# A change to a kernel

A Trainium2 kernel in Tile. Each change is traced through the code before it is run; then its result is given, and at the end why.

## The inputs

From the reference program:

~~~python
D_MODEL = 1024
BATCH = 1
SEQ = 128
DEPTH = 1
DEC_BATCH = 1
DEC_SEQ = 512
PAST_LEN = 256
GRID_W = 64
HEAD_DIM = 64
MIX_A = D_MODEL // 2
MIX_B = D_MODEL // 4
MIX_C = D_MODEL - MIX_A - MIX_B
N_HEADS_A = MIX_A // (2 * HEAD_DIM)
KEY_DIM_B = HEAD_DIM
VAL_DIM_B = HEAD_DIM
N_HEADS_B = MIX_B // VAL_DIM_B
N_HEADS_C = MIX_C // HEAD_DIM
N_KV_C = N_HEADS_C // 2
GQA_GROUP = N_HEADS_C // N_KV_C
D_FF = 4 * D_MODEL
Q_BLOCK = 128
CHUNK = 64
ROPE_THETA = 10000.0
ROPE_AXIS_PAIRS = HEAD_DIM // 4
ALPHA = (2 * DEPTH) ** 0.25
BETA = (8 * DEPTH) ** -0.25
LN_EPS = 1e-6
RMS_EPS = 1e-6
F_MIN = 1e-6
PROJ_SIZES = (MIX_A, MIX_A, MIX_A,
              N_HEADS_B * KEY_DIM_B, N_HEADS_B * KEY_DIM_B,
              N_HEADS_B * KEY_DIM_B,
              N_HEADS_B * VAL_DIM_B, N_HEADS_B * VAL_DIM_B,
              MIX_C, N_KV_C * HEAD_DIM, N_KV_C * HEAD_DIM)
N_IN = sum(PROJ_SIZES)
kernel_name = 'hybrid_diffusion_diffattn_hgrn2_gqa_step'
~~~

The reference program's inputs, by name, type and shape:

~~~text
x_prompt: float32 [1, 128, 1024]
x_sample: float32 [1, 512, 1024]
cache_a_k: float32 [1, 1, 256, 4, 2, 64]
cache_a_v: float32 [1, 1, 256, 4, 128]
cache_c_k: float32 [1, 1, 256, 2, 64]
cache_c_v: float32 [1, 1, 256, 2, 64]
state_b_fwd: float32 [1, 1, 4, 64, 64]
state_b_bwd: float32 [1, 1, 4, 64, 64]
c: float32 [1, 1024]
c_ctx: float32 [1024]
w_ada: float32 [1, 1024, 6144]
b_ada: float32 [1, 6144]
w_in: float32 [1, 1024, 3328]
w_out: float32 [1, 1024, 1024]
lam_q1: float32 [1, 64]
lam_k1: float32 [1, 64]
lam_q2: float32 [1, 64]
lam_k2: float32 [1, 64]
subln_g: float32 [1, 128]
lb_logits_fwd: float32 [1, 256]
lb_logits_bwd: float32 [1, 256]
gnorm_g: float32 [1, 64]
qnorm_g: float32 [1, 64]
knorm_g: float32 [1, 64]
ln1_g: float32 [1, 1024]
ln1_b: float32 [1, 1024]
ln2_g: float32 [1, 1024]
ln2_b: float32 [1, 1024]
w_ff1: float32 [1, 1024, 4096]
w_ff2: float32 [1, 4096, 1024]
~~~

## The kernel

This version passes the check below. Parts that the changes do not touch are left out, as marked.

~~~python
import itertools
import math
from contextlib import ExitStack
import numpy as np
import concourse.bass as bass
import concourse.tile as tile
from concourse import mybir
from concourse._compat import with_exitstack
F32 = mybir.dt.float32
F32R = mybir.dt.float32r
U8 = mybir.dt.uint8
AF = mybir.ActivationFunctionType
ALU = mybir.AluOpType
AX = mybir.AxisListType
PSUM = bass.MemoryType.PSUM
P = 128
D = 1024
NK = D // P
NTOK = 640
NT = NTOK // P
NLAT = 512
NPAST = 256
NKEY = NLAT + NPAST
NKC = NKEY // P
HD = 64
NHA = 4
NHB = 4
DFF = 4 * D
NF = DFF // P
HALF = NTOK // 2
ALPHA = 2.0 ** 0.25
LAM_INIT = 0.8 - 0.6 * math.exp(0.0)
EPS = 1e-6
F_MIN = 1e-6
LN_FLOOR = 1e-19
LAM_MAX = 1e24
X_FLOOR = -40.0
QSCALE = HD ** -0.5
CH = 64
NCH = NTOK // CH
LEVELS = (32, 16, 8)
GROUPS = ((0, 2), (2, 3))
GMAX = 3 * P
# ... lines 44 to 50 stand in the diff
COL_C = 2816
def f32(ap):
    return ap.bitcast(F32)
@with_exitstack
def hybrid_layer_kernel(ctx: ExitStack, tc: tile.TileContext, T):
    nc = tc.nc
# ... lines 57 to 63 stand in the diff
    sel = ctile("sel", [P, 2 * P], F32R)
    grows = ctile("grows", [P, D], F32R)
    eps = ctile("eps", [P, 1])
# ... lines 67 to 85 stand in the diff
            r0 = row0 + s * kper * P
            for c0, w in cols:
                nc.sync.dma_start(
                    rv[:, :, off : off + w],
                    src[r0 : r0 + kper * P, c0 : c0 + w].rearrange("(k p) n -> p k n", p=P),
                )
                off += w
            hv = hi.rearrange("p (k n) -> p k n", n=n)
            if swap:
                for k in range(kper):
                    h_, l_ = (v[:, k, 0:256].rearrange("p (h d c) -> p d h c", d=2, h=2) for v in (hv, lv))
                    split(h_, l_, rv[:, k, 0:256].rearrange("p (d h c) -> p d h c", d=2, h=2))
                if n > 256:
                    split(hv[:, :, 256:n], lv[:, :, 256:n], rv[:, :, 256:n])
            else:
                split(hi, lo, raw)
            for k in range(kper):
                out.append((hv[:, k, :], lv[:, k, :]))
        return out
    def mm3(ps, s, m, start, stop):
        PE.matmul(ps, s[0], m[0], start=start, stop=False)
        PE.matmul(ps, s[0], m[1], start=False, stop=False)
        PE.matmul(ps, s[1], m[0], start=False, stop=stop)
    def xcols(k, c0, n):
        return (xh[:, k, c0 : c0 + n], xl[:, k, c0 : c0 + n])
    cs = ctile("cs", [P, NK, MC])
    def ada_rows(r, ps, parts, bias=None):
        n = r.shape[1]
        for k in range(NK):
            g = k % 4 * MC
            PE.matmul(ps[g : g + MC, 0:n], cs[:, k, :], parts[k], start=(k < 4), stop=(k >= 4))
        if bias is None:
            A.copy(r, ps[:, 0:n])
        else:
            V.tensor_tensor(r, ps[:, 0:n], bias, op=ALU.add)
    masks = ctile("masks", [P, 4, CH], U8)
    sc1 = ctile("sc1", [P, NK, 2])
    sh1 = ctile("sh1", [P, NK, 2])
    sc2 = ctile("sc2", [P, NK, 2])
    sh2 = ctile("sh2", [P, NK, 2])
    colc = ctile("colc", [P, 37])
    selc = ctile("selc", [P, 2])
    lows = ctile("lows", [P, 1])
    big = ctx.enter_context(ExitStack())
    mixed_pool = big.enter_context(tc.tile_pool(name="mixp", bufs=1))
    mixed = mixed_pool.tile([P, NK, NTOK], F32, tag="mixed", name="mixed")
# ... lines 132 to 135 left out
    startps = ExitStack()
    NXT, NMISC, NADA = 1, 1, 1
    pp = startps.enter_context(tc.tile_pool(name="startps", bufs=1, space=PSUM, reuse_waits="tile"))
    with ExitStack() as sctx:
        sp = sctx.enter_context(tc.tile_pool(name="startsb", bufs=1, reuse_waits="tile"))
# ... lines 141 to 153 left out
        A.activation(sg, ps0[:, 0:16], AF.Exp, scale=-1.0)
# ... lines 155 to 160 left out
        V.tensor_tensor(selc, ident[:, 0:2], ident[:, 32:34], op=ALU.add)
        V.tensor_tensor(selc, selc, ident[:, 64:66], op=ALU.add)
        V.tensor_tensor(selc, selc, ident[:, 96:98], op=ALU.add)
        def ada_load(j):
            parts = []
            for s in range(2):
                raw = sp.tile([P, 4, 2, P], F32, tag="adar0", name=f"adaw{j}_{s}", bufs=12)
                for i, c0 in enumerate((D + j * P, j * P)):
                    nc.sync.dma_start(
                        raw[:, :, i, :],
                        T["w_ada"][s * 512 : (s + 1) * 512, c0 : c0 + P].rearrange("(k p) n -> p k n", p=P),
                    )
                parts += [raw[:, k].rearrange("p a b -> p (a b)") for k in range(4)]
            return parts
        def x_load(j):
            x_j = sp.tile([P, NT, P], F32, tag="x", name=f"x{j}", bufs=4)
            csl = slice(j * P, (j + 1) * P)
            nc.sync.dma_start(x_j[:, 0, :], T["x_prompt"][:, csl])
            nc.sync.dma_start(x_j[:, 1:NT, :], T["x_sample"][:, csl].rearrange("(t p) n -> p t n", p=P))
# ... lines 180 to 183 left out
        for j in range(ahead):
            ada_q.append(ada_load(j))
            x_q.append(x_load(j))
        acc = [pp.tile([P, 512], F32, tag=f"acc{i}", name=f"acc{i}") for i in range(5)]
        w01 = []
        def first_load(s):
            w01.extend(wslots(f"wfq{s}", T["w_in"], ((COL_FF, P), (COL_FB, P), (COL_QB, P)), 2, row0=s * 2 * P, nslot=1, swap=True))
        def first_gemm(j, cols):
            for i in cols:
                h, l = (w[:, i * P : (i + 1) * P] for w in w01[j])
                for st, mv, first, last in ((h, xh, True, False), (h, xl, False, False), (l, xh, False, True)):
                    PE.matmul(acc[i][:, 0:384], st, mv[:, j, 0:384], start=first and j == 0, stop=last and j == NK - 1)
                    PE.matmul(acc[3 + i // 2][:, i % 2 * 256 : i % 2 * 256 + 256], st, mv[:, j, 384:NTOK],
                              start=first and j == 0 and i != 1, stop=last and j == NK - 1 and i > 0,
                              skip_group_check=True)
        with tc.manual_schedule(engines={mybir.EngineType.PE}):
            for j in range(NK):
# ... lines 201 to 203 left out
                if j + ahead < NK:
                    ada_q.append(ada_load(j + ahead))
                    x_q.append(x_load(j + ahead))
# ... lines 207 to 221 left out
                r = sp.tile([P, 2 * P], F32, tag="adar", name=f"adar{j}", bufs=2)
                ada_rows(r, pp.tile([P, 512], F32, tag="ada", name=f"psada_s{j}", bufs=NADA), ada)
                px = pp.tile([P, 512], F32, tag="xt", name=f"psx{j}", bufs=NXT)
                for t in range(1, NT):
# ... lines 226 to 232 left out
                V.tensor_scalar(sc1[:, j, :], pm[:, P : P + 2], b1c[:, 8 + j : 9 + j], 1.0, op0=ALU.add, op1=ALU.add)
                V.tensor_scalar(sh1[:, j, :], pm[:, P + 2 : P + 4], b1c[:, j : j + 1], None, op0=ALU.add)
                xm = sp.tile([P, NTOK], F32, tag="xm", name=f"xm{j}", bufs=2)
                A.activation(xm[:, 0:P], pm[:, 0:P], AF.Identity, scale=sc1[:, j, 1:2], bias=sh1[:, j, 1:2])
                A.activation(xm[:, P:NTOK], px, AF.Identity, scale=sc1[:, j, 0:1], bias=sh1[:, j, 0:1])
                split(xh[:, j, :], xl[:, j, :], xm)
                if j >= LAG:
                    first_gemm(j - LAG, (1, 2))
            for j in range(NK - LAG, NK):
                first_gemm(j, range(3))
    p1 = big.enter_context(tc.tile_pool(name="p1", bufs=1, reuse_waits="tile"))
# ... lines 244 to 251 left out
    def b_tile(h):
        return mixed[:, 5, :] if h == 2 else p1t(("b_b0", "b_b1", "", "u3")[h], [P, NTOK], name=f"b_b{h}")
    bk, bb, bq = {}, {}, {}
    for i, kind in enumerate("bbq"):
        dst = b_tile(i) if kind == "b" else p1t("u4", [P, NTOK], name="b_q0")
        for sl, ps in ((slice(0, 384), acc[i][:, 0:384]), (slice(384, NTOK), acc[3 + i // 2][:, i % 2 * 256 : i % 2 * 256 + 256])):
            if kind == "b":
                V.tensor_scalar_max(dst[:, sl], ps, X_FLOOR)
            else:
                A.copy(dst[:, sl], ps)
# ... lines 262 to 265 left out
    startps.close()
    pps = big.enter_context(tc.tile_pool(name="p1ps", bufs=2, space=PSUM, reuse_waits="tile"))
    scanm = p1t("u11", [P, NTOK], name="scanm")
# ... lines 269 to 280 left out
    V.tensor_reduce(lows, id4[:, :, 1, :], axis=AX.XY, op=ALU.add, negate=True)
    selw = p1t("selw", [P, 2])
    V.tensor_reduce(selw, id4[:, :, :, 0:2].rearrange("p j b v -> p v j b"), axis=AX.XY, op=ALU.add)
    for v in range(2):
        V.tensor_scalar(sel[:, v * P : (v + 1) * P], ident, 0.0, selw[:, v : v + 1], op0=ALU.mult, op1=ALU.add)
# ... lines 286 to 288 left out
    def lam_():
        lamv = p1t("tmp", [P, 4, HD], bufs=3, name="lamv")
        for i, nm in enumerate(("lam_q1", "lam_k1", "lam_q2", "lam_k2")):
            nc.gpsimd.dma_start(lamv[:, i, :], T[nm].to_broadcast([P, HD]))
        lprod = p1t("tmp", [P, 2, HD], bufs=3, name="lprod")
        V.tensor_tensor(lprod, lamv[:, 0::2, :], lamv[:, 1::2, :], op=ALU.mult)
        V.tensor_reduce(lam[:, 0:2], lprod, axis=AX.X, op=ALU.add)
        A.activation(lam[:, 0:2], lam[:, 0:2], AF.Exp)
        V.tensor_tensor(lam[:, 2:3], lam[:, 0:1], lam[:, 1:2], op=ALU.subtract)
# ... lines 298 to 310 left out
    V.tensor_tensor(lbt[:, 0, :], colc[:, 17:21], colc[:, 17:21], op=ALU.subtract)
# ... lines 312 to 314 left out
    V.tensor_tensor(lbt[:, 3, :], lbt[:, 2, :], lbt[:, 2, :], op=ALU.subtract)
    V.tensor_scalar(lbt[:, 4, :], lbt[:, 3, :], -1.0, 1.0, op0=ALU.mult, op1=ALU.add)
    def fm_gemm(ps, wk, c0, a):
        sl = slice(a * HALF, (a + 1) * HALF)
        for k in range(NK):
            mm3(ps[:, 0:HALF], (wk[k][0][:, c0 : c0 + P], wk[k][1][:, c0 : c0 + P]), (xh[:, k, sl], xl[:, k, sl]),
                k == 0, k == NK - 1)
    def sigmoid_(t):
        A.activation(t, t, AF.Exp, scale=-1.0)
        A.activation(t, t, AF.Ln, bias=one)
        A.activation(t, t, AF.Exp, scale=-1.0)
    def gates(h):
        x = b = bb[h]
        k = mixed[:, 4, :] if h == 2 else p1t(("b_k0", "b_k1", "", "ao")[h], [P, NTOK], name=f"b_k{h}")
        sigmoid_(x)
        V.tensor_scalar(x, x, lbt[:, 4, h : h + 1], lbt[:, 3, h : h + 1], op0=ALU.mult, op1=ALU.add)
        V.tensor_scalar_max(x, x, F_MIN)
        V.tensor_scalar(k, x, -1.0, 1.0, op0=ALU.mult, op1=ALU.add)
        A.activation(x, x, AF.Ln)
        V.tensor_tensor_scan(b[0:HD], scanm[0:HD], x[0:HD], 0.0, op0=ALU.mult, op1=ALU.add)
        V.tensor_tensor_scan(b[HD:P, ::-1], scanm[HD:P], x[HD:P, ::-1], 0.0, op0=ALU.mult, op1=ALU.add)
        bk[h] = k
    def fm_half(name, wk, c0, a, evac):
        ps = ps_mm(f"ps{name}{a}")
# ... lines 339 to 353 left out
        V.tensor_tensor(q, q, t, op=ALU.mult)
    def tok_gemm(name, c0, dst, eng):
        wk = wslots(f"w{name}", T["w_in"], ((c0, 256),), 4)
# ... lines 357 to 371 left out
    for st in sts:
# ... lines 373 to 377 left out
    def b_scores(h):
# ... lines 379 to 381 left out
        src = bq[h // 2][(h % 2) * HD : (h % 2 + 1) * HD, :]
# ... lines 383 to 387 left out
        st = sts[h % 2]
# ... lines 389 to 398 left out
        V.tensor_tensor(qhat, qhat, q, op=ALU.mult)
        khts = []
        for p0, npair in GROUPS:
# ... lines 402 to 404 left out
            sl = slice(t0, t0 + n)
# ... lines 406 to 413 left out
            pt = ps_o(f"pskht{h}{p0}")
# ... lines 415 to 419 left out
            def blocks(dst, kt, qt, w, first, rows_=slice(0, P)):
                for i in range(n // w):
                    o = i * w % P
                    tc_ = slice(i * w, (i + 1) * w)
                    c0 = i * w // P * CH + i * w % CH
# ... lines 425 to 465 left out
    def b_state(h, parts):
        hc, att, qhat, dec, st, stn, khts = parts
# ... lines 468 to 487 left out
    def b_out(h, parts):
        hc, att, qhat, dec, st, stn, khts = parts
# ... lines 490 to 492 left out
        with tc.manual_schedule(engines={mybir.EngineType.PE}):
# ... lines 494 to 496 left out
            for c in range(NCH):
                PE.matmul(d(c), qhat[:, c * CH : (c + 1) * CH], st[:, c, :], start=False, stop=c >= NCH - 2,
                          skip_group_check=True)
# ... lines 500 to 502 left out
    def b_final():
# ... lines 504 to 511 left out
        A.activation(ss, ss, AF.Ln, scale=1.0 / HD, bias=eps)
        A.activation(ss, ss, AF.Exp, scale=-0.5)
# ... lines 514 to 517 left out
        V.tensor_tensor(sq, sq, g1, op=ALU.mult)
        V.tensor_tensor(o1, o1, sq, op=ALU.mult)
        for i in range(2):
            pt = ps_s(f"psbt{i}")
# ... lines 522 to 533 left out
        V.tensor_tensor(dst, dst, tmp, op=ALU.add)
# ... lines 535 to 542 left out
        g.src = (ck, cv)
# ... lines 544 to 548 left out
        for dst, src in zip((g.ck, g.cv), g.src):
# ... lines 550 to 563 left out
        for lo, n, srcs in ((0, NLAT, [z[:, g.kcol : g.kcol + P] for z in g.z[1:]]),
                            (NLAT, NPAST, [g.ck[:, 0, :], g.ck[:, 1, :]])):
# ... lines 566 to 572 left out
    def queries(g, pairs):
        if not hasattr(g, "q"):
            g.q = {}
        for j, (col, ms) in enumerate(pairs):
# ... lines 577 to 579 left out
            for hf, (tag, m) in enumerate(ms):
                qd = p1t(g.qtags[tag], [P, NLAT], F32R, name=f"q{g.name}{tag}")
                ql = p1t(g.ltags[tag], [P, NLAT], F32R, name=f"ql{g.name}{tag}")
                src = pq[hf * HD : (hf + 1) * HD, :]
# ... lines 584 to 587 left out
                V.scalar_tensor_tensor(ql[r], src, QSCALE, f32(qd[r]), op0=ALU.mult, op1=ALU.subtract)
                A.mul(qd[o], src, QSCALE)
                g.q[tag] = (qd, ql, m)
    def ctx_qk(g, qcols, kcol):
# ... lines 592 to 594 left out
        for i, c in enumerate(list(qcols) + [kcol]):
            PE.transpose(pc[:, i * P : (i + 1) * P], g.z[0][:, c : c + P], ident)
        A.mul(g.cqk[:, 0:n, :].rearrange("p a b -> p (a b)"), pc[:, 0 : n * P], QSCALE)
        A.copy(g.cqk[:, 2, :], pc[:, n * P : (n + 1) * P])
    def softmax_map(g, tag, t, sm, col, name):
        qd, ql, m = g.q[tag]
        ps = ps_s(f"pss{name}")
        qs = slice((t - 1) * P, t * P)
        for lo, n in ((0, 512), (512, 256)):
            PE.matmul(ps[:, lo : lo + n], qd[:, qs], g.k[m][:, lo : lo + n], start=True, stop=False)
            PE.matmul(ps[:, lo : lo + n], ql[:, qs], g.k[m][:, lo : lo + n], start=False, stop=True)
        nm = p1t("a_nm", [P, 1], bufs=4, name=f"nm{name}")
        V.tensor_reduce(nm, ps[:, 0:NKEY], axis=AX.X, op=ALU.max, negate=True)
        pr = p1t(f"u{next(p_count) % 3}", [P, NKEY], name=f"p{name}")
        A.activation(pr, ps[:, 0:NKEY], AF.Exp, bias=nm, accum_out=sm[:, col : col + 1])
        return pr
    def transpose_p(pr, name):
        tags = ("u4", "u5", "a_vh", "a_vl") if name[0] == "C" else ("u4", "u5")
        pT = p1t(tags[next(pt_count) % len(tags)], [P, NKC, P], name=f"pT{name}")
        for s in range(2):
            pt = ps_o(f"pst{name}{s}")
            for c in range(3):
                PE.transpose(pt[:, c * P : (c + 1) * P], pr[:, (3 * s + c) * P : (3 * s + c + 1) * P], ident)
            dst = pT[:, 3 * s : 3 * s + 3, :].rearrange("p c t -> p (c t)")
            if s:
                V.tensor_copy(dst, pt[:, 0:384])
            else:
                A.copy(dst, pt[:, 0:384])
        return pT
    def av(po, g, pT, c0, n):
        for c in range(NKC):
            PE.matmul(po, pT[:, c, :], vals(g, c, c0, n), start=(c == 0), stop=(c == NKC - 1))
    pt_count = itertools.count()
    p_count = itertools.count()
    def a_gemm(h):
# ... lines 630 to 632 left out
        wk = wslots(f"wa{h}", T["w_in"], [(c + h * P, P) for c in (COL_QA, COL_KA, COL_VA)], 2)
        def tile_(t):
            ps = ps_mm(f"psA{h}{t}")
            for k in range(NK):
                mm3(ps[:, 0:384], xcols(k, t * P, P), wk[k], k == 0, k == NK - 1)
            if t == 0:
                z = z_tile(g, t)
                A.copy(z[:, 0:384], ps[:, 0:384])
                nc.gpsimd.dma_start(T["new_a_k"][:, h * P : (h + 1) * P], z[:, P : 2 * P])
                nc.gpsimd.dma_start(T["new_a_v"][:, h * P : (h + 1) * P], z[:, 2 * P : 3 * P])
            else:
                z = z_tile(g, t)
                rope(z[:, 0:256], ps[:, 0:256], z[:, 256:512], t - 1, 4)
                A.copy(z[:, 256:384], ps[:, 256:384])
            g.z.append(z)
        g.tiles = [lambda t=t: tile_(t) for t in range(NT)]
        return g
    def a_squares(g, t):
        sq = p1t("b_kht", [P, GMAX], bufs=2, name=f"sq{g.name}{t}")
        A.activation(sq[:, 0:P], g.o[:, t, :], AF.Square, accum_out=g.ss[:, t : t + 1])
    def a_norm(g, h):
        A.activation(g.ss, g.ss, AF.Ln, scale=1.0 / P, bias=epsA)
        A.activation(g.ss, g.ss, AF.Exp, scale=-0.5)
        for lo, hi in ((0, 1), (1, NT)):
            po = ps_o(f"psao{h}{lo}")
            for t in range(lo, hi):
                V.tensor_scalar(g.o[:, t, :], g.o[:, t, :], g.ss[:, t : t + 1], None, op0=ALU.mult)
                PE.transpose(po[:, (t - lo) * P : (t - lo + 1) * P], g.o[:, t, :], ident)
            A.mul(mixed[:, blk[h], lo * P : hi * P], po[:, 0 : (hi - lo) * P], subc)
    def a_ctx(g, h):
        ps = ps_s(f"pscs{h}").rearrange("p (m k) -> p m k", m=2)
        for m in range(2):
            r = slice(m * HD, (m + 1) * HD)
            PE.matmul(ps[:, m, 0:P], g.cqk[r, 0, :], g.cqk[r, 2, :], start=True, stop=True)
        nm = p1t("a_cnm", [P, 2], bufs=2, name=f"cnm{h}")
        sm = p1t("a_csm", [P, 2], bufs=2, name=f"csm{h}")
        V.tensor_reduce(nm, ps[:, :, 0:P], axis=AX.X, op=ALU.max, negate=True)
        pr = p1t("tmp", [P, GMAX], bufs=3, name=f"cp{h}")
        for m in range(2):
            A.activation(pr[:, m * P : (m + 1) * P], ps[:, m, 0:P], AF.Exp, bias=nm[:, m : m + 1],
                         accum_out=sm[:, m : m + 1])
        V.reciprocal(sm, sm)
        V.tensor_tensor(sm, sm, cvec, op=ALU.mult)
        V.tensor_scalar(pr[:, P : 2 * P], pr[:, P : 2 * P], sm[:, 1:2], None, op0=ALU.mult)
        V.scalar_tensor_tensor(pr[:, 0:P], pr[:, 0:P], sm[:, 0:1], pr[:, P : 2 * P], op0=ALU.mult, op1=ALU.add)
        pt = ps_o(f"psct{h}")
        PE.transpose(pt[:, 0:P], pr[:, 0:P], ident)
        A.copy(pr[:, 2 * P : 3 * P], pt[:, 0:P])
# ... lines 681 to 684 left out
    def a_prep(g, h):
        queries(g, [(0, ((2 * (h % 2), 0), (2 * (h % 2) + 1, 1)))])
        keys(g)
        g.o = p1t(("ao", "ao2")[h % 2], [P, NT, P], name=f"ao{h}")
        g.ss = p1t("ass", [P, NT], bufs=2, name=f"ass{h}")
        g.rs = {}
    def a_unit(g, h, t):
        nm = f"A{h}{t}"
        def s1():
            sm = p1t("a_sm", [P, 2], bufs=3, name=f"sm{nm}")
            pr = [softmax_map(g, 2 * (h % 2) + m, t, sm, m, f"{nm}{m}") for m in range(2)]
            rs = p1t("a_rs", [P, 3], bufs=4, name=f"rs{nm}")
            V.reciprocal(rs[:, 0:2], sm)
            V.scalar_tensor_tensor(rs[:, 2:3], sm[:, 0:1], lam[:, 7:8], rs[:, 1:2], op0=ALU.mult, op1=ALU.mult)
            V.scalar_tensor_tensor(pr[0], pr[1], rs[:, 2:3], pr[0], op0=ALU.mult, op1=ALU.add)
            g.rs[t] = rs
            return pr[0]
        def s3(pT):
            po = ps_o(f"psav{nm}")
# ... lines 704 to 706 left out
            if t == NT - 1:
                a_norm(g, h)
        return s1, s3, nm
    def pipeline(units, pre, post):
        prs, pts = {}, {}
        for n in range(len(units) + 2):
            for f in pre.get(n, ()):
                f()
            if n < len(units):
                prs[n] = units[n][0]()
            m = n - 1
            if 0 <= m < len(units):
                pts[m] = transpose_p(prs.pop(m), units[m][2])
            m = n - 2
            if 0 <= m < len(units):
                units[m][1](pts.pop(m))
            for f in post.get(n, ()):
                f()
    def c_gemm():
# ... lines 726 to 728 left out
        wk = wslots("wc", T["w_in"], ((COL_C, 512),), 2)
        def tile_(t):
            ps = ps_mm(f"psC{t}")
            for k in range(NK):
                mm3(ps, xcols(k, t * P, P), wk[k], k == 0, k == NK - 1)
            sq = p1t("tmp", [P, GMAX], bufs=3, name=f"csq{t}")
            ss = p1t("c_ss", [P, 6], bufs=2, name=f"css{t}")
            A.activation(sq, ps[:, 0:384], AF.Square)
            V.tensor_reduce(ss, sq.rearrange("p (g v) -> p g v", v=HD), axis=AX.X, op=ALU.add)
            A.activation(ss, ss, AF.Ln, scale=1.0 / HD, bias=eps)
            A.activation(ss, ss, AF.Exp, scale=-0.5)
# ... lines 740 to 748 left out
            for lo, n, gg in ((0, 4, qng), (256, 2, kng)):
                zz = zn[:, lo : lo + n * HD].rearrange("p (g v) -> p g v", v=HD)
                V.tensor_tensor(zz, zz, gg.rearrange("p (o v) -> p o v", o=1).to_broadcast([P, n, HD]), op=ALU.mult)
            if t == 0:
                A.copy(z[:, 384:512], ps[:, 384:512])
                nc.gpsimd.dma_start(T["new_c_k"], z[:, 256:384])
                nc.gpsimd.dma_start(T["new_c_v"], z[:, 384:512])
            else:
                rt = p1t("tmp", [P, GMAX], bufs=3, name=f"rt{t}")
                rope(z[:, 0:384], zn, rt, t - 1, 6)
                A.copy(z[:, 384:512], ps[:, 384:512])
            g.z.append(z)
        g.tiles = [lambda t=t: tile_(t) for t in range(NT)]
        return g
    def c_ctx(g):
        ps = ps_s("psccs").rearrange("p (n k) -> p n k", n=2)
        for j in range(4):
            n = j // 2
            r = slice(n * HD, (n + 1) * HD)
            PE.matmul(ps[:, n, (j % 2) * P : (j % 2 + 1) * P], g.cqs[j][r, :], g.cqk[r, 2, :], start=True, stop=True)
        nm = p1t("c_cnm", [P, 4])
        sm = p1t("c_csm", [P, 4])
        V.tensor_reduce(nm.rearrange("p (n m) -> p n m", n=2), ps[:, :, 0:256].rearrange("p n (m k) -> p n m k", m=2), axis=AX.X, op=ALU.max, negate=True)
        pr = p1t("b_xs", [P, 512], name="cpC")
        for j in range(4):
            A.activation(pr[:, j * P : (j + 1) * P], ps[:, j // 2, (j % 2) * P : (j % 2 + 1) * P], AF.Exp, bias=nm[:, j : j + 1],
# ... lines 775 to 778 left out
        pt = ps_o("pscct")
        for j in range(4):
            PE.transpose(pt[:, j * P : (j + 1) * P], pr[:, j * P : (j + 1) * P], ident)
        A.copy(pr, pt)
        po = ps_o("pscco")
        for j in range(4):
            v0 = g.vcol + (j // 2) * HD
            r = slice(j % 2 * HD, (j % 2 + 1) * HD)
            PE.matmul(po[r, j // 2 * P : (j // 2 + 1) * P], g.z[0][:, v0 : v0 + HD], pr[:, j * P : (j + 1) * P],
                      start=True, stop=True)
        A.copy(mixed[:, 6:8, 0:P], po[:, 0:256].rearrange("p (i n) -> p i n", i=2))
    def c_ctx_qk(g):
# ... lines 791 to 793 left out
        for i, c in enumerate((0, P, 256)):
            PE.transpose(pc[:, i * P : (i + 1) * P], g.z[0][:, c : c + P], ident)
        A.copy(g.cqk[:, 2, :], pc[:, 256:384])
# ... lines 797 to 804 left out
    def c_unit(g, t, j):
        nm = f"C{t}{j}"
        def s1():
            sm = p1t("c_sm", [P, 1], bufs=3, name=f"sm{nm}")
            pr = softmax_map(g, j, t, sm, 0, nm)
# ... lines 810 to 812 left out
        def s3(pT):
# ... lines 814 to 818 left out
            n = j // 2
            for c in range(NKC):
                v = vals(g, c, n * HD, HD)
                for r, w in ((slice(0, HD), g.pT), (slice(HD, P), pT)):
                    PE.matmul(g.po[r, n * P : (n + 1) * P], v, w[:, c, :], start=(c == 0), stop=(c == NKC - 1))
            if j == 3:
                A.copy(mixed[:, 6:8, t * P : (t + 1) * P], g.po[:, 0:256].rearrange("p (i n) -> p i n", i=2))
        return s1, s3, nm
    brow = const.tile([P, 2 * P], F32, tag="brow", name="brow")
    G.memset(brow, 0.0)
    def ada_part(c0, ps, r, bias=None):
        parts = []
        for s, tag in enumerate(("wh", "wl")):
            raw = wp.tile([P, 4, 256], F32, tag=tag, name=f"wad{c0}_{s}", bufs=NWS)
            nc.sync.dma_start(raw, T["w_ada"][s * 512 : (s + 1) * 512, c0 : c0 + 256].rearrange("(k p) n -> p k n", p=P))
            parts += [raw[:, k, :] for k in range(4)]
        ada_rows(r, ps, parts, bias)
    def ada_cols(c0, dst, k0, bias, r):
        pm = ps_mm(f"psada{c0}")
        ada_part(c0, pm, r)
        pm = pm[:, 256:260]
        for i in range(2):
# ... lines 841 to 850 stand in the diff
    gr, parts, tok, wks = {}, {}, {}, {}
    def scores(h):
        parts[h] = b_scores(h)
    def load(name):
        if name == "q1":
            wks[name] = wslots("wq1", T["w_in"], ((COL_QB + P, P),), 8)
        elif name == "fb2":
            wks[name] = wslots("wfb2", T["w_in"], ((COL_FF + P, P), (COL_FB + P, P)), 4, swap=True)
        elif name == "ib":
            tok[name] = tok_gemm("ib", COL_IB, ib, A.copy)
        elif name == "gb":
            tok[name] = tok_gemm("gb", COL_IB + 256, gb, A.copy)
        else:
            gr[0] = a_gemm(0)
    def start(h):
        gr[h] = a_gemm(h) if h < NHA else c_gemm()
    def tiles(h, *ts):
        for t in ts:
            gr[h].tiles[t]()
    def prep(h):
        cache(gr[h])
        if h < NHA:
# ... lines 873 to 882 left out
    def ada(i, tag):
        r = p1t(tag, [P, 2 * P], name=f"ada{i}")
        if i < 8:
            c, dst, bias = ((3, sh2, 21), (4, sc2, 29))[i // 4]
            ada_cols(c * D + i % 4 * 256, dst, i % 4 * 2, bias, r)
        else:
            gate_part(2 * D + i % 4 * 256, ps_mm, r, i % 4)
# ... lines 890 to 904 left out
    b_state(0, parts[0])
# ... lines 906 to 912 left out
    b_out(0, parts[0])
    tok["gb"](4)
    b_state(1, parts[1])
# ... lines 916 to 919 left out
    b_out(1, parts[1])
# ... lines 921 to 930 left out
    b_state(2, parts[2])
# ... lines 932 to 935 left out
    b_state(3, parts[3])
    lam_()
    gr[0].tiles[4]()
    b_out(2, parts[2])
    prep(0)
    prep_ctx(0)
    nu = NT - 1
    units = [None] * (NHA * nu + 4 * nu)
    pre, post = {}, {}
    for h in range(NHA):
        for t in range(1, NT):
            n = h * nu + t - 1
            pre.setdefault(n, []).append(lambda n=n, h=h, t=t: units.__setitem__(n, a_unit(gr[h], h, t)))
    def put(n, *fs):
        post.setdefault(n, []).extend(fs)
    put(0, lambda: b_out(3, parts[3]))
# ... lines 952 to 983 left out
    put(14, lambda: prep(4))
    put(16, lambda: queries(gr[NHA], [(P, ((2, 1), (3, 1)))]))
    put(18, lambda: prep_ctx(4))
    put(19, lambda: ada(11, "b_k0"))
    put(20, lambda: ada(8, "b_k0"))
    for t in range(1, NT):
        for j in range(4):
            n = NHA * nu + (t - 1) * 4 + j
            pre.setdefault(n, []).append(lambda n=n, t=t, j=j: units.__setitem__(n, c_unit(gr[NHA], t, j)))
    pipeline(units, pre, post)
    a2 = ctile("a2", [P, NK, 2])
    b2 = ctile("b2", [P, NK, 2])
    for v in range(2):
        V.tensor_tensor(a2[:, :, v], sc2[:, :, v], colc[:, 0:8], op=ALU.mult)
        V.tensor_tensor(b2[:, :, v], sc2[:, :, v], colc[:, 8:16], op=ALU.mult)
    V.tensor_tensor(b2, b2, sh2, op=ALU.add)
    for lo, n in ((0, 384), (384, 256)):
        for k in range(NK):
            split(xh[:, k, lo : lo + n], xl[:, k, lo : lo + n], mixed[:, blk[k], lo : lo + n])
    big.close()
    xnp = ctx.enter_context(tc.tile_pool(name="xnp", bufs=1, reuse_waits="tile"))
# ... lines 1005 to 1017 stand in the diff
            row = rowp.tile([P, 512], F32, tag=f"row{v}", name=f"{name}{n}{v}")
            pm = ps_f(f"psab{name}{n}{v}")
            PE.matmul(pm, sel[:, v * P : (v + 1) * P], grows[:, n * 512 : (n + 1) * 512], start=True, stop=True)
            A.copy(row, pm)
            out.append(row)
        return out
    def small(tag, shape, name, bufs=2):
        return rowp.tile(shape, F32, tag=tag, name=name, bufs=bufs)
    def residual(t, n, ps, grow, alpha):
        sl = slice(n * 512, (n + 1) * 512)
        g = grow[1 if t == 0 else 0]
        tmp = small("t2k", [P, 512], f"rt{alpha}{t}{n}", 3)
        V.tensor_tensor(tmp, ps, g, op=ALU.mult)
        if alpha is None:
            V.tensor_tensor(xn[:, t, sl], xn[:, t, sl], tmp, op=ALU.add)
        else:
            V.scalar_tensor_tensor(xn[:, t, sl], xn[:, t, sl], alpha, tmp, op0=ALU.mult, op1=ALU.add)
    stats = {}
    def half_stats(t, n, tagn):
        if n == 0:
            stats[t] = rowp.tile([P, 2, 6], F32, tag=f"bs{t}", name=f"bs{tagn}{t}")
        V.bn_stats(stats[t][:, n, :], xn[:, t, n * 512 : (n + 1) * 512])
    def mean_rstd(t, tagn):
        mv = small("mv", [P, 3], f"mv{tagn}{t}")
        V.bn_aggr(mv[:, 0:2], stats[t])
        A.activation(mv[:, 1:2], mv[:, 1:2], AF.Ln, bias=eps)
        A.activation(mv[:, 1:2], mv[:, 1:2], AF.Exp, scale=-0.5)
        V.tensor_scalar(mv[:, 2:3], mv[:, 0:1], -1.0, None, op0=ALU.mult)
        return mv[:, 2:3], mv[:, 1:2]
    def normalize(t):
        nmu, rstd = mean_rstd(t, "a")
        V.tensor_tensor(nmu, nmu, rstd, op=ALU.mult)
# ... lines 1050 to 1072 stand in the diff
            residual(t, n, ps, g1r, ALPHA)
            half_stats(t, n, "a")
            if n == 1:
# ... lines 1076 to 1151 stand in the diff
                nmu, rstd = mean_rstd(t, "b")
                for q in range(2):
                    sl = slice(q * 512, (q + 1) * 512)
                    V.scalar_tensor_tensor(xn[:, t, sl], xn[:, t, sl], nmu, l2[0][q], op0=ALU.add, op1=ALU.mult)
                for q in range(2):
                    sl = slice(q * 512, (q + 1) * 512)
                    V.scalar_tensor_tensor(xn[:, t, sl], xn[:, t, sl], rstd, l2[1][q], op0=ALU.mult, op1=ALU.add)
                    dst = T["y_prompt"] if t == 0 else T["y_sample"][(t - 1) * P : t * P, :]
                    nc.sync.dma_start(dst[:, sl], xn[:, t, sl])
_SHAPES = {
    "x_prompt": (128, 1024), "x_sample": (512, 1024),
    "cache_a_k": (256, 512), "cache_a_v": (256, 512), "cache_c_k": (256, 128), "cache_c_v": (256, 128),
    "state_b_fwd": (4, 64, 64), "state_b_bwd": (4, 64, 64), "c": (8, 128), "c_ctx": (8, 128),
    "w_ada": (1024, 6144), "b_ada": (1, 6144), "w_in": (1024, 3328), "w_out": (1024, 1024),
    "lam_q1": (1, 64), "lam_k1": (1, 64), "lam_q2": (1, 64), "lam_k2": (1, 64), "subln_g": (1, 128),
    "lb_logits_fwd": (4, 64), "lb_logits_bwd": (4, 64), "gnorm_g": (1, 64), "qnorm_g": (1, 64),
    "knorm_g": (1, 64), "ln1_g": (1, 1024), "ln1_b": (1, 1024), "ln2_g": (1, 1024), "ln2_b": (1, 1024),
    "w_ff1": (1024, 4096), "w_ff2": (4096, 1024),
}
_OUTS = [
    ("y_prompt", (128, 1024), (1, 128, 1024)), ("y_sample", (512, 1024), (1, 512, 1024)),
    ("new_a_k", (128, 512), (1, 1, 128, 4, 2, 64)), ("new_a_v", (128, 512), (1, 1, 128, 4, 128)),
# ... lines 1174 to 1176 left out
def _constants():
# ... lines 1178 to 1192 left out
    scanm = np.ones((P, NTOK), f)
# ... lines 1194 to 1196 left out
def kernel(**inputs):
# ... lines 1198 to 1201 left out
    def add(name, a):
# ... lines 1203 to 1205 left out
    for name, shape in _SHAPES.items():
        add(name, np.asarray(inputs[name]).reshape(shape))
    add("b_ada8", np.asarray(inputs["b_ada"]).reshape(48, 128))
    add("ln1_g8", np.asarray(inputs["ln1_g"]).reshape(8, 128))
    add("ln1_b8", np.asarray(inputs["ln1_b"]).reshape(8, 128))
    for name, a in _constants().items():
        add(name, a)
    for name, shape, _ in _OUTS:
# ... lines 1214 to 1217 left out
    return tuple(r.results[0][f"out_{name}"].reshape(full) for name, _, full in _OUTS)
~~~

## The check

Each version is built for the chip and then run in the instruction-level simulator with its race detector on. The run must end, and the outputs must be finite and agree with the reference within bounds. A version can fail by a data race, a semaphore race, a deadlock, NaN or inf, wrong values, a read of memory that it has not written, or a refusal by the build. The simulator fills memory that was never written with NaN and refuses most reads of bytes that still belong to an earlier tile. Tile gives a tile its slot at its first write; tiles of one tag take their slots in the order in which the code first writes them, while other ready work may be reordered; a deadlock over slots is found when the kernel is built.

## Change 1, to the kernel above

~~~diff
--- before.py
+++ after.py
@@ -44,7 +44,6 @@
 MC = 32
 NWS = 5
 NWR = 2
-GC = 6
 WPOS = (0, 1, 3, 5)
 COL_QA, COL_KA, COL_VA = 0, 512, 1024
 COL_QB, COL_FF, COL_FB, COL_IB = 1536, 1792, 2048, 2304
@@ -57,7 +56,9 @@
     V, A, G, PE = nc.vector, nc.scalar, nc.gpsimd, nc.tensor
     A.preload_act_table_set("natural_log_exp_and_others")
     const = ctx.enter_context(tc.tile_pool(name="const", bufs=1))
-    wp = ctx.enter_context(tc.tile_pool(name="wp", bufs=NWS))
+    right = ctx.enter_context(ExitStack())
+    wp = right.enter_context(tc.tile_pool(name="wp", bufs=NWS, side="right"))
+    xp = right.enter_context(tc.tile_pool(name="xp", bufs=1, side="right"))
     def ctile(name, shape, dtype=F32):
         return const.tile(shape, dtype, tag=name, name=name)
     ident = ctile("ident", [P, P])
@@ -67,19 +68,19 @@
     one = ctile("one", [P, 1])
     G.memset(eps, EPS)
     G.memset(one, 1.0)
-    xh = ctile("xh", [P, NK, NTOK], F32R)
-    xl = ctile("xl", [P, NK, NTOK], F32R)
+    xh = xp.tile([P, NK, NTOK], F32R, tag="xh", name="xh")
+    xl = xp.tile([P, NK, NTOK], F32R, tag="xl", name="xl")
     def split(hi, lo, src):
         A.copy(hi, src)
         V.tensor_tensor(lo, src, f32(hi), op=ALU.subtract)
-    def wslots(name, src, cols, kper, row0=0, nslot=None, swap=False):
+    def wslots(name, src, cols, kper, row0=0, nslot=None, swap=False, pool=wp):
         n = sum(w for _, w in cols)
         nslot = nslot or NK // kper
         out = []
         for s in range(nslot):
-            raw = wp.tile([P, kper * n], F32, tag="wr", name=f"{name}_r{s}", bufs=NWR)
-            lo = wp.tile([P, kper * n], F32R, tag="wl", name=f"{name}_l{s}", bufs=NWS)
-            hi = wp.tile([P, kper * n], F32R, tag="wh", name=f"{name}_h{s}", bufs=NWS)
+            raw = pool.tile([P, kper * n], F32, tag="wr", name=f"{name}_r{s}", bufs=NWR)
+            lo = pool.tile([P, kper * n], F32R, tag="wl", name=f"{name}_l{s}", bufs=NWS)
+            hi = pool.tile([P, kper * n], F32R, tag="wh", name=f"{name}_h{s}", bufs=NWS)
             lv = lo.rearrange("p (k n) -> p k n", n=n)
             rv = raw.rearrange("p (k n) -> p k n", n=n)
             off = 0
@@ -841,10 +842,13 @@
             PE.matmul(pm[:, 2 * i : 2 * i + 2], r[:, i * P : (i + 1) * P], selc, start=True, stop=True)
         for i in range(2):
             V.tensor_scalar(dst[:, k0 + i, :], pm[:, 2 * i : 2 * i + 2], colc[:, bias + k0 + i : bias + k0 + i + 1], None, op0=ALU.add)
-    def gate_part(c0, getps, r, i):
+    def gate_part(c0, getps, r, i, parts=None, ps=None):
         for p in (0, 16):
             nc.gpsimd.dma_start(brow[p : p + 2, :], T["b_ada"][:, c0 : c0 + 256].to_broadcast([2, 256]))
-        ada_part(c0, getps(f"psadag{c0}"), r, brow)
+        if parts is None:
+            ada_part(c0, getps(f"psadag{c0}"), r, brow)
+        else:
+            ada_rows(r, ps, parts, brow)
         g = grows[:, i * 256 : (i + 1) * 256]
         A.copy(g, r)
         V.scalar_tensor_tensor(g, f32(g), lows, r, op0=ALU.mult, op1=ALU.add)
@@ -1005,13 +1009,25 @@
     xn = xnp.tile([P, NT, D], F32, tag="xn", name="xn")
     for t in range(NT):
         nc.gpsimd.dma_start(xn[:, t, :], T["x_prompt"] if t == 0 else T["x_sample"][(t - 1) * P : t * P, :])
-    hp = ctx.enter_context(tc.tile_pool(name="hidp", bufs=NF, reuse_waits="tile"))
-    fps = ctx.enter_context(tc.tile_pool(name="ffps", bufs=8, space=PSUM, reuse_waits="tile"))
+    rowp = ctx.enter_context(tc.tile_pool(name="rowp", bufs=1, reuse_waits="tile"))
+    stp = ctx.enter_context(tc.tile_pool(name="stp", bufs=2, reuse_waits="tile"))
+    dram = ctx.enter_context(tc.tile_pool(name="hdram", bufs=1, space=bass.MemoryType.DRAM))
+    stens = ctx.enter_context(ExitStack())
+    sps = stens.enter_context(tc.tile_pool(name="stens", bufs=1, reuse_waits="tile"))
+    psums = ctx.enter_context(ExitStack())
+    fps = [psums.enter_context(tc.tile_pool(name="outps", bufs=8, space=PSUM, reuse_waits="tile"))]
     def ps_f(name):
-        return fps.tile([P, 512], F32, tag="f", name=name)
-    def htile(name):
-        return hp.tile([P, NTOK], F32, tag="hid", name=name)
-    rowp = ctx.enter_context(tc.tile_pool(name="rowp", bufs=1, reuse_waits="tile"))
+        return fps[0].tile([P, 512], F32, tag="f", name=name)
+    sums = {}
+    def parts(pool, *names):
+        for n in names:
+            sums[n] = [pool.tile([P, 4, HALF], F32R, tag=f"{n}{p}", name=f"{n}{p}") for p in "hl"]
+    parts(sps, "a11", "a12", "s2", "s1", "a22")
+    rawp = ExitStack()
+    raws = rawp.enter_context(tc.tile_pool(name="quads", bufs=1, reuse_waits="tile"))
+    raws = {(i, j): raws.tile([P, 4, HALF], F32, tag=f"q{i}{j}", name=f"q{i}{j}") for i in range(2) for j in range(2)}
+    def st_tile(name):
+        return stp.tile([P, 2, NTOK], F32, tag="st", name=name)
     def gate_rows(name, n):
         out = []
         for v in range(2):
@@ -1050,23 +1066,38 @@
         A.activation(xn[:, t, :], xn[:, t, :], AF.Identity, scale=rstd, bias=nmu)
     def to_h2(t):
         v = 1 if t == 0 else 0
+        parts = ((0, 64, 0, 256), (64, 64, 1, 0)) if t == 2 else ((0, P, t // 3, t * P - t // 3 * HALF),)
         for q in range(2):
             pt = ps_f(f"psh{t}{q}")
             for k in range(4):
                 kk = q * 4 + k
                 PE.transpose(pt[:, k * P : (k + 1) * P], xn[:, t, kk * P : (kk + 1) * P], ident)
-            h2 = small("t2k", [P, 4, P], f"h2{t}{q}", 3)
             for k in range(4):
                 kk = q * 4 + k
-                A.activation(h2[:, k, :], pt[:, k * P : (k + 1) * P], AF.Identity,
-                             scale=a2[:, kk, v : v + 1], bias=b2[:, kk, v : v + 1])
-            ksl = slice(q * 4, (q + 1) * 4)
-            split(xh[:, ksl, t * P : (t + 1) * P], xl[:, ksl, t * P : (t + 1) * P], h2)
-    torder = (0, 1, 2, 3, 4)
+                for o, n, th, c0 in parts:
+                    A.activation(raws[th, q][:, k, c0 : c0 + n], pt[:, k * P + o : k * P + o + n], AF.Identity,
+                                 scale=a2[:, kk, v : v + 1], bias=b2[:, kk, v : v + 1])
+    def split_sum(n, src, cols=slice(0, HALF)):
+        split(sums[n][0][:, :, cols], sums[n][1][:, :, cols], src[:, :, cols])
+    def first_sums(s1, s2, *span):
+        c = slice(*span)
+        V.tensor_tensor(s1[:, :, c], raws[1, 0][:, :, c], raws[1, 1][:, :, c], op=ALU.add)
+        V.tensor_tensor(s2[:, :, c], s1[:, :, c], raws[0, 0][:, :, c], op=ALU.subtract)
+        split_sum("s2", s2, c)
+        split_sum("s1", s1, c)
+        split_sum("a22", raws[1, 1], c)
+    def last_sums(s2):
+        s3 = st_tile("s3r").rearrange("p a b -> p (a b)").rearrange("p (k n) -> p k n", n=HALF)
+        V.tensor_tensor(s3, raws[0, 0], raws[1, 0], op=ALU.subtract)
+        V.tensor_tensor(s2, raws[0, 1], s2, op=ALU.subtract)
+        rawp.close()
+        parts(stens.enter_context(tc.tile_pool(name="stens2", bufs=1, reuse_waits="tile")), "s3", "s4")
+        split_sum("s3", s3)
+        split_sum("s4", s2)
     for n in range(2):
         g1r = gate_rows("g1", n)
         wk = wslots(f"wo{n}", T["w_out"], ((n * 512, 512),), 2)
-        for t in torder:
+        for t in range(NT):
             ps = ps_f(f"pswo{n}{t}")
             for k in range(NK):
                 mm3(ps, xcols(k, t * P, P), wk[k], k == 0, k == NK - 1)
@@ -1076,76 +1107,189 @@
                 normalize(t)
                 if 0 < t < 4:
                     to_h2(t - 1)
-    def row_halves(nm):
+    for n, q in (("a11", (0, 0)), ("a12", (0, 1))):
+        split_sum(n, raws[q])
+    psums.close()
+    right.close()
+    fps[0] = psums.enter_context(tc.tile_pool(name="ffps", bufs=2, space=PSUM, reuse_waits="tile"))
+    mid = ExitStack()
+    fw = mid.enter_context(tc.tile_pool(name="fw", bufs=1, side="right", reuse_waits="tile"))
+    def l_rows(nm, get):
         out = []
         for q in range(2):
-            r = htile(f"{nm}{q}")[:, 0:512]
+            r = get(f"{nm}{q}")
             nc.gpsimd.dma_start(r, T[nm][:, q * 512 : (q + 1) * 512].to_broadcast([P, 512]))
             out.append(r)
         return out
-    l1 = [row_halves("ln1_g"), row_halves("ln1_b")]
+    NU = NF // 2
+    hid = {}
+    def weights(u):
+        r = fw.tile([P, 2, 4, 2, P], F32, tag="fr", name=f"wf_r{u}", bufs=2)
+        for i in range(2):
+            nc.sync.dma_start(
+                r[:, i].rearrange("p k c n -> p k (c n)"),
+                T["w_ff1"][i * 512 : (i + 1) * 512, u * 256 : (u + 1) * 256].rearrange("(k p) n -> p k n", p=P),
+            )
+        t = fw.tile([P, 4, 4, P], F32, tag="ft", name=f"wf_t{u}")
+        w = {}
+        for tag, names, src in (("f1", ("b11",), r[:, 0:1, :, 0, :]), ("f2", ("b21", "b22"), r[:, 1].rearrange("p k c n -> p c k n")),
+                                ("f3", ("t1", "t3", "t2", "t4"), t)):
+            if tag == "f3":
+                V.tensor_tensor(t[:, 0:2], r[:, :, :, 1, :], r[:, 0].rearrange("p k c n -> p c k n"), op=ALU.subtract)
+                V.tensor_tensor(t[:, 2], r[:, 1, :, 1, :], t[:, 0], op=ALU.subtract)
+                V.tensor_tensor(t[:, 3], r[:, 1, :, 0, :], t[:, 2], op=ALU.subtract)
+            hi, lo = (fw.tile([P, len(names), 4, P], F32R, tag=f"{tag}{p}", name=f"w{tag}{p}{u}", bufs=2) for p in "hl")
+            split(hi, lo, src)
+            w.update((n, (hi[:, i], lo[:, i])) for i, n in enumerate(names))
+        return w
+    class Unit:
+        pass
+    units = {}
+    def unit(u, w):
+        g = Unit()
+        g.w = w
+        g.ps = {b: fps[0].tile([P, 512], F32, tag=b, name=f"ps{b}{u}") for b in "xyz"}
+        g.h = st_tile(f"hid{u}")
+        return g
+    def prod(u, b, sn, wn, start):
+        g = units[u]
+        ps = g.ps[b][:, 0:HALF]
+        sh, sl = sums[sn]
+        wh, wl = g.w[wn]
+        for k in range(4):
+            for i, (a_, b_) in enumerate(((wh, sh), (wh, sl), (wl, sh))):
+                PE.matmul(ps, a_[:, k, :], b_[:, k, :], start=start and k == 0 and i == 0, stop=k == 3 and i == 2,
+                          skip_group_check=True)
+    def keep(u, i):
+        t = fw.tile([P, HALF], F32, tag="fs", name=f"hs{u}{i}", bufs=4)
+        A.copy(t, units[u].ps["x"][:, 0:HALF])
+        return t
+    def relu2(v, src, on_act):
+        if on_act:
+            A.activation(v, src, AF.Relu)
+            A.activation(v, v, AF.Square)
+        else:
+            V.scalar_tensor_tensor(v, src, 0.0, src, op0=ALU.max, op1=ALU.mult)
+    def out_sum(u, b, kept, j, th, on_act):
+        g = units[u]
+        v = g.h[:, j, th * HALF : (th + 1) * HALF]
+        V.tensor_tensor(v, g.ps[b][:, 0:HALF], kept, op=ALU.add)
+        relu2(v, v, on_act)
+    def m1(u):
+        prod(u, "x", "a11", "b11", True)
+        units[u].s1 = keep(u, 1)
+    def m2(u):
+        prod(u, "y", "a12", "b21", True)
+        out_sum(u, "y", units[u].s1, 0, 0, False)
+    def m6(u):
+        prod(u, "x", "s2", "t2", False)
+        units[u].s2 = keep(u, 2)
+    def m5(u):
+        prod(u, "z", "s1", "t1", True)
+    def m7(u):
+        prod(u, "x", "s3", "t3", False)
+        out_sum(u, "z", keep(u, 3), 1, 1, False)
+    def m4(u):
+        prod(u, "x", "a22", "t4", False)
+        relu2(units[u].h[:, 0, HALF:NTOK], units[u].ps["x"][:, 0:HALF], True)
+        store(u, 0)
+    def m3(u):
+        prod(u, "z", "s4", "b22", False)
+        out_sum(u, "z", units[u].s2, 1, 0, True)
+        store(u, 1)
+    parked = {}
+    def store(u, j):
+        i = 2 * u + j
+        t = units[u].h[:, j, :]
+        if i < NF - 4:
+            parked[i] = dram.tile([P, NTOK], F32, tag=f"hd{i}", name=f"hd{i}")
+            nc.gpsimd.dma_start(parked[i], t)
+        else:
+            hid[i] = t
+    def gate2(i):
+        r = fw.tile([P, 2, 4, 2, P], F32, tag="fr", name=f"wad2{i}", bufs=2).rearrange("p i k c n -> p i k (c n)")
+        c0 = 5 * D + i * 256
+        for h in range(2):
+            nc.sync.dma_start(r[:, h], T["w_ada"][h * 512 : (h + 1) * 512, c0 : c0 + 256].rearrange("(k p) n -> p k n", p=P))
+        gate_part(c0, None, small("t2k", [P, 512], f"adar2{i}", 3)[:, 0:256], i, [r[:, h, k] for h in range(2) for k in range(4)],
+                  fps[0].tile([P, 512], F32, tag="f", name=f"psadag2{i}"))
+    s1r, s2r = (st_tile(n).rearrange("p a b -> p (a b)").rearrange("p (k n) -> p k n", n=HALF) for n in ("s1r", "s2r"))
+    with tc.manual_schedule(engines={mybir.EngineType.PE}):
+        to_h2(3)
+        first_sums(s1r, s2r, 0, 192)
+        unit_weights = [weights(0), weights(1)]
+        for u in range(2):
+            units[u] = unit(u, unit_weights[u])
+        m1(0)
+        m2(0)
+        m1(1)
+        to_h2(4)
+        first_sums(s1r, s2r, 192, HALF)
+        last_sums(s2r)
+        m2(1)
+        for u in range(2):
+            m6(u)
+            m5(u)
+        for u in range(2):
+            m7(u)
+            m4(u)
+            m3(u)
+        for u in range(2, NU):
+            units[u] = unit(u, weights(u))
+            m1(u)
+            if u > 2:
+                m4(u - 1)
+                m3(u - 1)
+            m2(u)
+            m6(u)
+            m5(u)
+            m7(u)
+            if 8 <= u < 12:
+                gate2(u - 8)
+        m4(NU - 1)
+        m3(NU - 1)
+    psums.close()
+    mid.close()
+    stens.close()
+    fps[0] = ctx.enter_context(tc.tile_pool(name="endps", bufs=8, space=PSUM, reuse_waits="tile"))
+    hp = ctx.enter_context(tc.tile_pool(name="hidp", bufs=NF - 4, reuse_waits="tile"))
+    gp = ctx.enter_context(tc.tile_pool(name="gp", bufs=8, side="right", reuse_waits="tile"))
+    wp = ctx.enter_context(tc.tile_pool(name="wp2", bufs=NWS, side="right", reuse_waits="tile"))
+    l1 = [l_rows(nm, lambda name: hp.tile([P, NTOK], F32, tag="hid", name=name)[:, 0:512]) for nm in ("ln1_g", "ln1_b")]
     for q in range(2):
         for i in range(2):
             A.mul(l1[i][q], l1[i][q], ALPHA)
-    hid = []
-    def ff1_unit(i, a, wk, j):
-        ps = ps_f(f"psf{i}{a}")
-        for k in range(NK):
-            h, l = wk[k][0][:, j * P : (j + 1) * P], wk[k][1][:, j * P : (j + 1) * P]
-            sl = slice(a * HALF, (a + 1) * HALF)
-            PE.matmul(ps[:, 0:HALF], h, xh[:, k, sl], start=(k == 0), stop=False)
-            PE.matmul(ps[:, 0:HALF], h, xl[:, k, sl], start=False, stop=False)
-            PE.matmul(ps[:, 0:HALF], l, xh[:, k, sl], start=False, stop=(k == NK - 1))
-        hs = hid[i][:, a * HALF : (a + 1) * HALF]
-        A.activation(hs, ps[:, 0:HALF], AF.Relu)
-        V.tensor_tensor(hs, hs, ps[:, 0:HALF], op=ALU.mult)
-    wff = {}
-    for c in range(NF // 2):
-        wff[c] = wslots(f"wf{c}", T["w_ff1"], ((c * 256, 256),), 4)
-        for j in range(2):
-            hid.append(htile(f"hid{2 * c + j}"))
-        if c < 2:
-            for j in range(2):
-                ff1_unit(2 * c + j, 0, wff[c], j)
-                if c == 0:
-                    to_h2(NT - 2 + j)
-            if c == 1:
-                for i in range(4):
-                    ff1_unit(i, 1, wff[i // 2], i % 2)
-        else:
-            for j in range(2):
-                for a in range(2):
-                    ff1_unit(2 * c + j, a, wff[c], j)
-        if 2 <= c < 2 + NT:
-            t = c - 2
-            for q in range(2):
-                sl = slice(q * 512, (q + 1) * 512)
-                V.tensor_tensor(xn[:, t, sl], xn[:, t, sl], l1[0][q], op=ALU.mult)
-                V.tensor_tensor(xn[:, t, sl], xn[:, t, sl], l1[1][q], op=ALU.add)
-        if GC <= c < GC + 4:
-            gate_part(5 * D + (c - GC) * 256, ps_f, small("t2k", [P, 512], f"adar{c}", 3)[:, 0:256], c - GC)
+    for t in range(NT):
+        for q in range(2):
+            sl = slice(q * 512, (q + 1) * 512)
+            V.tensor_tensor(xn[:, t, sl], xn[:, t, sl], l1[0][q], op=ALU.mult)
+            V.tensor_tensor(xn[:, t, sl], xn[:, t, sl], l1[1][q], op=ALU.add)
+    order = [NF - 4, NF - 3] + list(range(NF - 4)) + [NF - 2, NF - 1]
+    for i in range(NF - 4):
+        hid[i] = hp.tile([P, NTOK], F32, tag="hid", name=f"hidb{i}")
+        nc.gpsimd.dma_start(hid[i], parked[i])
     for n in range(2):
         acc = [ps_f(f"psy{n}{t}") for t in range(NT)]
         last = NF - 8
-        wall = []
-        for s in range(NF // 2):
-            wk = wslots(f"wg{n}_{s}", T["w_ff2"], ((n * 512, 512),), 2, row0=s * 256, nslot=1)
-            for j in range(2):
-                i = 2 * s + j
-                hh, hl = xh[:, i % 8, :], xl[:, i % 8, :]
-                split(hh, hl, hid[i])
-                wall.append(wk[j])
-                if i < last:
-                    for t in range(NT):
-                        ts_ = slice(t * P, (t + 1) * P)
-                        mm3(acc[t], (hh[:, ts_], hl[:, ts_]), wk[j], i == 0, False)
+        wall, hall = [], []
+        for m, i in enumerate(order):
+            if i % 2 == 0:
+                wk = wslots(f"wg{n}_{i}", T["w_ff2"], ((n * 512, 512),), 2, row0=i * P, nslot=1, pool=wp)
+            hh, hl = (gp.tile([P, NTOK], F32R, tag=f"g{p}", name=f"g{p}{n}{i}") for p in "hl")
+            split(hh, hl, hid[i])
+            wall.append(wk[i % 2])
+            hall.append((hh, hl))
+            if m < last:
+                for t in range(NT):
+                    ts_ = slice(t * P, (t + 1) * P)
+                    mm3(acc[t], (hh[:, ts_], hl[:, ts_]), wk[i % 2], m == 0, False)
         g2r = gate_rows("g2", n)
         if n == 1:
-            l2 = [row_halves("ln2_g"), row_halves("ln2_b")]
+            l2 = [l_rows(nm, lambda name: hp.tile([P, NTOK], F32, tag="hid", name=name)[:, 0:512]) for nm in ("ln2_g", "ln2_b")]
         for t in range(NT):
             ts_ = slice(t * P, (t + 1) * P)
-            for i in range(last, NF):
-                mm3(acc[t], (xh[:, i % 8, ts_], xl[:, i % 8, ts_]), wall[i], False, i == NF - 1)
+            for m in range(last, NF):
+                mm3(acc[t], (hall[m][0][:, ts_], hall[m][1][:, ts_]), wall[m], False, m == NF - 1)
             residual(t, n, acc[t], g2r, None)
             half_stats(t, n, "b")
             if n == 1:
~~~

### Trace

**Step 1. The hunks.**
- `GC` goes. Pool `wp` moves to `side="right"`, the new pool `xp` opens there too, and `xh` and `xl` move from `const` to `xp`.
- `wslots` gains `pool=wp`. `gate_part` gains `parts` and `ps`.
- `hidp` and the 8-bank PSUM pool give way to `rowp`, `stp` (tag `st`, 2 slots of 5120 B), a DRAM pool, `stens` (ten tiles), `quads` (four tiles) and `outps`.
- `to_h2` writes `raws[th, q]`. `first_sums` and `last_sums` are new, and `last_sums` closes `quads` and opens `stens2`.
- FF1 becomes seven products per unit on PSUM tags x, y and z. Hidden tiles are parked in DRAM and reloaded into `hp`, and FF2 runs from `gp` and `wp2`.

**Step 2. Is the product algebra right?** `t[:, 0:2]` gives B12−B11 (t1) and B22−B12 (t3). Then t2 = B22−t1 and t4 = B21−t2.
- x takes M1, then +M6, +M7 and +A22·t4, which is C21. y + M1 is C11.
- z = M5, plus x after M7, is C22. z + S4·B22, plus x after M6, is C12.
- The destinations `out_sum(..., 0, 0)`, `(1, 1)`, `(1, 0)` and `h[:, 0, HALF:NTOK]` match these. The values are right.

**Step 3. Do the token columns fill the quads?** Tile 2 splits into 64 columns at `raws[0]` 256 and 64 at `raws[1]` 0. Tile 3 starts at 384−320 = 64 and tile 4 at 192. `first_sums(0, 192)` follows `to_h2(3)`, and `(192, HALF)` follows `to_h2(4)`. No quad column is read unwritten.

**Step 4. PSUM.** `ffps` holds x, y, z and f at 2 banks each, 8 in all. `prod(..., False)` adds onto x after `keep` has read it. The Trainium skill's PSUM page says a matmul without `first_mm` adds where the written bit is set, and that engine reads and writes do not change the bits; each tile has its own bank, so no other group clears them. `m1(4)` takes the slot of x(2), whose last reader `m4(2)` stands one trip earlier.

**Step 5. Rebound names.** `parts` and `units` are rebound after `pipeline(units, pre, post)` has run every closure that read the old ones. The default `pool=wp` was bound at the `def`, and FF2 passes `pool=wp` explicitly. These do no harm.

**Step 6. Space.**
- Before `right.close()`, left: xn 20480, `stp` 10240, `stens` 51200, `quads` 20480. Right: `wp` 12 × 4096 = 49152, `xp` 40960. Sum: 192512.
- `rowp` adds about 10624 and the printed const tiles about 8608, giving about 211744 B against about 212,800 (about 208 KiB).
- `fw`: 16384 + 8192 + 8192 + 16384 + 32768 + 5120 = 87040, below the 90112 freed on the right.
- The end phase has `hp` 71680, `gp` 40960 and `wp2` 49152, and comes to the same 211744.
- Const tiles in left-out lines could use the roughly 1,100 B left. The printed lines show no overflow.

**Step 7. Tag `st`, slot by slot.** The pool has `bufs=2`. In code order the first writes are:
1. s1r and s2r, by `first_sums(s1r, s2r, 0, 192)`. Both slots are now taken.
2. hid0, by `m2(0)`, whose `out_sum(u, "y", units[u].s1, 0, 0, False)` writes `g.h[:, 0, 0:320]`.
3. s3r, by `V.tensor_tensor(s3, raws[0, 0], raws[1, 0], op=ALU.subtract)` in `last_sums`.
4. hid1, by `m2(1)`.

Does hid0 block PE? `m1(1)` uses the other x slot and `to_h2(4)` uses tag f, so the PE order runs on. The second `first_sums` then completes, with no new slot, and s1r is released. hid0 takes that slot.

**Step 8. Who frees a slot for s3r?** The candidates are s2r and hid0.
- hid0 is held until `m4(0)` and the store after it. In the manual PE order `m4(0)` follows `m7(0)`, which reads `sums["s3"]`, split from s3r. So hid0 cannot be freed before s3r is written.
- s2r is last read by `split_sum("s4", s2)`, a later code line. Can that be reordered ahead? `V.tensor_tensor(s2, raws[0, 1], s2, ...)` needs nothing of s3r, so that part can go first.

**Step 9. Can the s4 split go first?** It writes s4h and s4l in `stens2`, opened just after `rawp.close()`. `quads` was the top pool on the left, above `stens`, so `stens2` starts at its base.
- `quads`, at 5120 B each: q00 at 0, q01 at 5120, q10 at 10240, q11 at 15360.
- `stens2`: s3h at 0, s3l at 5120, s4h at 10240, s4l at 15360.

So s4h lies on q10. With `reuse_waits="tile"`, its first write waits for q10's release, and q10's last reader is the s3 subtraction `raws[0, 0] - raws[1, 0]`.

The chain closes: the s3 subtraction waits for a slot of `st`; that slot is s2r's; s2r waits for the s4 split; the s4 split waits for q10; q10 waits for the s3 subtraction. A wait on the whole old pool would close it too.

**Step 10. Could the order of slots break it?** If s3r took s1r's slot ahead of hid0 the chain would open. But tiles of one tag are first written in code order, and `m2(0)` stands before `last_sums`. No schedule reorders that.

**Step 11. The rest, briefly.** `parked` is written and read through tracked DRAM tiles. `hid[28..31]` stay in the two `st` slots of units 14 and 15. In FF2 the last eight entries of `order` are 22 to 27, 30 and 31: four weight slots of 5 and eight of 8 in `gp`. The four l1 tiles release `hid` slots once xn is scaled. No further fault shows.

**Step 12. Weighing.** The algebra, PSUM use and later pools hold. The cycle over tag `st` and the quads' bytes is present on every schedule and would be met when the build places slots, before anything runs. Its one layout assumption is that both pools lay their tags out in creation order. The forecast is a deadlock found by the build.

Verdict before the run: it deadlocks (chance of passing: 12 in 100).

### Result

The version deadlocked.

~~~text
DeadlockException: Deadlock detected!
Tile wf2h2_5912 (needed by I-5914, InstTensorCopy from kernel.py::74) is waiting for a slot of tag 'f2h' of pool 'fw' (bufs=2); all of that tag's slots are held by wf2h0_5619, wf2h1_5638.
Tile wf_r4_6123 (needed by I-6124, InstDMACopy from kernel.py::1129) is waiting for a slot of tag 'fr' of pool 'fw' (bufs=2); all of that tag's slots are held by wf_r2_5904, wf_r3_5997.
Tile s3r_5725 (needed by I-5726, InstTensorTensor from kernel.py::1091) is waiting for a slot of tag 'st' of pool 'stp' (bufs=2); all of that tag's slots are held by hid0_5652, s2r_5582.
Tile wf_t3_6000 (needed by I-6009, InstTensorTensor from kernel.py::1138) is waiting for a slot of tag 'ft' of pool 'fw' (bufs=1); all of that tag's slots are held by wf_t2_5907.
Tile wf3h2_5919 (needed by I-5921, InstTensorCopy from kernel.py::74) is waiting for a slot of tag 'f3h' of pool 'fw' (bufs=2); all of that tag's slots are held by wf3h0_5626, wf3h1_5645.
If the tiles on a line above must be live at the same time, raise bufs= for their tag or give some of them another tag.
  line 1359, in kernel: with tile.TileContext(nc) as tc:
~~~

## Trying a fix

Step 9 found this fault. The message's `s3r_5725`, refused tag `st` (`bufs=2`) by `hid0_5652` and `s2r_5582`, is its closing link; the `fr`, `ft`, `f2h` and `f3h` lines follow from stalled PE. The difference needs storage already held: s1r, dead after the second `first_sums`.

~~~diff
--- before.py
+++ after.py
@@ -1087,6 +1087,5 @@
         split_sum("s1", s1, c)
         split_sum("a22", raws[1, 1], c)
-    def last_sums(s2):
-        s3 = st_tile("s3r").rearrange("p a b -> p (a b)").rearrange("p (k n) -> p k n", n=HALF)
+    def last_sums(s3, s2):
         V.tensor_tensor(s3, raws[0, 0], raws[1, 0], op=ALU.subtract)
         V.tensor_tensor(s2, raws[0, 1], s2, op=ALU.subtract)
@@ -1226,5 +1225,5 @@
         to_h2(4)
         first_sums(s1r, s2r, 192, HALF)
-        last_sums(s2r)
+        last_sums(s1r, s2r)
         m2(1)
         for u in range(2):
~~~

The s3 subtraction now overwrites s1r after its splits and asks for no slot. It frees q10, so the s3 and s4 splits can run and release s1r and s2r to hid0 and hid1. PE reaches `to_h2(4)` without hid0, so its longer wait closes no cycle. Space is unchanged. The remaining risk is a later fault that the deadlock hid, in the parked hidden tiles or the end pools, where the recount finds none. Chance of passing: 85 in 100.

The patched version passed the check.

The pass confirms that writing the difference into s1r's storage cures the deadlock in the check and that no hidden fault shows there; the patched version was not run on a chip. The patch keeps all seven products and the parking. hid0 now waits for the s3 or s4 split. "needs storage already held" is too strong: a later first write of hid0 would leave s1r's slot to s3r.

## Why change 1 failed

The rule that slots go by first write in code order comes from the check's description. Under it a scratch tile that queues behind a tile whose release waits for that scratch needs another slot that comes free without it, and here s2r's slot did not. Before the change `hidp` gave the hidden tiles `bufs=NF` slots and these sums did not exist, so no difference stood in that queue.

On a chip. The build stops while the instructions are being ordered, so no program exists and nothing reaches a chip.

The trace in hindsight. The forecast was right. Steps 7 to 9 decided it, and they hold: the order of first writes, then the two holders, each unable to leave before s3r is written. The message prints exactly those holders. Step 8 ends the hold of hid0 too early: `m3(0)`, after `m4(0)`, still writes `g.h[:, 1, 0:320]`, and `store(u, 1)` reads it. Its conclusion stands, since `m3(0)` also comes after `m7(0)`.

Step 9 rests on a guess that tags are laid out in creation order, which step 12 admits; the message confirms that s2r stays held but not by which bytes. Step 6 left open const tiles in left-out lines; the patched version builds with the same pools, which settles that doubt. The pass also bears out step 11, which found no further fault.

To carry over. When scratch tiles share a tag with long-lived tiles, list the tag's first writes in code order and ask of each holder whether its last reader waits for the tile that wants the slot. Count also the waits of a pool opened on the bytes of one just closed.
